# A change to a kernel

A Trainium2 kernel in Tile for eight cores. Each change is traced through the code before it is run; then its result is given, and at the end why.

## The inputs

From the reference program:

~~~python
D_MODEL = 2048
BATCH = 1
SEQ = 256
DEPTH = 1
N_META = 16
GRID_W = 64
ROW_WIN = 8
COL_WIN = 16
NA_HEAD_DIM = 64
NA_WIDTH = D_MODEL // 2
NA_HEADS = NA_WIDTH // NA_HEAD_DIM
SSM_WIDTH = D_MODEL // 2
SSM_GROUP = 16
SSM_GROUPS = SSM_WIDTH // SSM_GROUP
SSM_STATE = 64
DT_MIN = 1e-3
DT_MAX = 1e-1
D_FF = ((8 * D_MODEL // 3 + 255) // 256) * 256
CONV_W = 3
RMS_EPS = 1e-6
IN_SPLITS = [NA_WIDTH, 2 * NA_WIDTH, 3 * NA_WIDTH, 3 * NA_WIDTH + SSM_WIDTH,
             3 * NA_WIDTH + SSM_WIDTH + D_MODEL]
IN_COLS = 3 * NA_WIDTH + SSM_WIDTH + 2 * D_MODEL
kernel_name = "hybrid_natten_s5_convffn_encoder"
~~~

The reference program's inputs, by name, type and shape, before any split over the cores:

~~~text
x: bfloat16 [1, 256, 2048]
meta_tokens: bfloat16 [16, 2048]
norm1_g: bfloat16 [1, 2048]
w_in: bfloat16 [1, 2048, 8192]
na_rpb: bfloat16 [1, 16, 15, 31]
ssm_lam_re: bfloat16 [1, 2, 64, 64]
ssm_lam_im: bfloat16 [1, 2, 64, 64]
ssm_log_step: bfloat16 [1, 2, 64]
ssm_b_re: bfloat16 [1, 2, 64, 64, 16]
ssm_b_im: bfloat16 [1, 2, 64, 64, 16]
ssm_c_re: bfloat16 [1, 2, 64, 16, 64]
ssm_c_im: bfloat16 [1, 2, 64, 16, 64]
ssm_d: bfloat16 [1, 1024]
w_glu: bfloat16 [1, 1024, 1024]
w_proj_na: bfloat16 [1, 1024, 2048]
w_proj_ssm: bfloat16 [1, 1024, 2048]
w_out: bfloat16 [1, 2048, 2048]
norm2_g: bfloat16 [1, 2048]
w_up: bfloat16 [1, 2048, 11264]
conv_w: bfloat16 [1, 3, 5632]
conv_b: bfloat16 [1, 5632]
w_down: bfloat16 [1, 5632, 2048]
final_g: bfloat16 [2048]
~~~

## The kernel

This version passes the check below. Parts that the changes do not touch are left out, as marked.

~~~python
import math
from contextlib import ExitStack
import concourse.bass as bass
import concourse.tile as tile
from concourse import mybir
BF = mybir.dt.bfloat16
F32 = mybir.dt.float32
ACT = mybir.ActivationFunctionType
ALU = mybir.AluOpType
AX = mybir.AxisListType
ET = mybir.EngineType
D = 2048
L = 272
NM = 16
FFC = 704
EPS = 1e-6
NEG = -1e30
TC = 8
NCH = L // TC
TOK = [(0, NM), (NM, 128), (NM + 128, 128)]
C0 = 14
M2 = L - C0
TOK2 = [(0, 2), (2, 128), (130, 128)]
NP = 17
def input_shard_spec():
    s8 = ("core_a", "core_b", "hbm")
# ... lines 27 to 46 left out
def kernel(tc: tile.TileContext, ins: dict, outs: list) -> None:
    nc = tc.nc
    V, S, G, T, SP = nc.vector, nc.scalar, nc.gpsimd, nc.tensor, nc.sync
    RG = [list(range(8))]
    out2 = outs[0].rearrange("b l d -> (b l) d")
    pid = SP.partition_id()
    with (
        tc.sbuf_pool(name="sb", bufs=1) as sb,
        tc.tile_pool(name="ps", bufs=3, space=bass.MemoryType.PSUM) as psp,
    ):
        def ps(shape, dt=F32, name="pt", tag="P"):
            return psp.tile(shape, dt, name=name, tag=tag, bufs=2 if tag == "X" else 3)
        def tl(shape, dt, name, tag=None):
            return sb.tile(shape, dt, name=name, tag=tag or name)
        def after(dma, ins):
            tc.add_manual_dep(dma.ins, ins.ins.name,
                              mybir.DependencyInfo(mybir.DependencyClass.Sync, mybir.DependencyReason.DATA))
        yg = tl([128, 8, M2], BF, "yg")
        og = tl([128, 8, M2], BF, "og")
        zg = tl([128, 8, M2], BF, "zg")
        mg = [tl([128, 8, M2], BF, f"mg{i}") for i in range(2)]
        hg = [tl([128, 8, M2], BF, f"hg{i}") for i in range(2)]
        pg = tl([8, M2], F32, "pg")
        shared = [yg, og, zg, pg] + mg + hg
        with tc.collective(replica_groups=RG, shared_outs=[t[:] for t in shared], sems=len(shared)) as cc:
            slot = {id(t): s for t, s in zip(shared, cc.sems)}
            def gather(dst, src, pat):
                s = slot[id(dst)]
                inc = cc.remote_dma_broadcast_einops(dst[:], src, remote_sem=s, repeat=pat)
                trig_ = cc.last_trigger
                cc.wait_inc(s, inc, acquire=[dst[:]])
                return trig_
            manual = ExitStack()
# ... lines 80 to 92 left out
            xh = [tl([128, 2, 1024], BF, f"xh{i}") for i in range(2)]
            SP.dma_start(out=xm[:], in_=ins["meta_tokens"][:, :])
            for hf in range(2):
                SP.dma_start(out=xh[hf][:], in_=ins["x"][0, :, hf * 1024:(hf + 1) * 1024]
                             .rearrange("(t p) c -> p t c", p=128))
            def xsrc(c, f):
                if c == 0:
                    return xm[:, f * 128:(f + 1) * 128]
                return xh[f // 8][:, c - 1, (f % 8) * 128:(f % 8 + 1) * 128]
# ... lines 102 to 134 left out
            epsc = tl([128, 1], F32, "epsc")
            V.memset(epsc[:], EPS)
            onesf = tl([8, 128], F32, "onesf")
            V.memset(onesf[:], 1.0)
            isd = 1.0 / math.sqrt(D)
            wps_ = ps([128, 128], F32, "warm", tag="S")
# ... lines 141 to 160 left out
            def load_win(n, idx, cuts):
                t = tl([128, 16, 128], BF, "wi_" + n, tag=f"w4_{idx}")
                m = 16 // cuts
                for c in range(cuts):
                    SP.dma_start(out=t[:, c * m:(c + 1) * m, :],
                                 in_=w_in[c * m * 128:(c + 1) * m * 128, bass.ds(col[n], 128)]
                                 .rearrange("(t p) n -> p t n", p=128))
                wi[n] = t
# ... lines 169 to 189 left out
            wus = [None] * 8
            def load_wu(pieces, behind=None):
                for j, ah in pieces:
                    w, lo = (384, 0) if j < 4 else (320, 384)
                    kq = j % 4
                    if wus[j] is None:
                        wus[j] = tl([128, 2, 4, w], BF, f"wu{j}", tag=["xT", "xh0", "xh1", "hl", "fp", "gp", "wx", "hh"][j])
                    d_ = SP.dma_start(out=wus[j][:, ah],
                                      in_=w_up[kq * 512:(kq + 1) * 512, bass.ds(pid * FFC + ah * 5632 + lo, w)]
                                      .rearrange("(t p) n -> p t n", p=128))
                    if behind is not None:
                        after(d_, behind)
            def wup(k, ah, i):
                j, c = (k // 4, i) if i < 3 else (4 + k // 4, i - 3)
                return wus[j][:, ah, k % 4, c * 128:(c + 1) * 128]
            def rows_to_cols(vec, n, name):
                vps = ps([128, 96], BF, "vps", tag="S")
                T.transpose(vps[:, 0:n], vec[0:n, :], idb[0:n, 0:n])
                vf = tl([128, n], F32, name)
                V.tensor_copy(vf[:], vps[:, 0:n])
                return vf
# ... lines 211 to 230 left out
            NQ = 17 + NCH
# ... lines 232 to 235 left out
            MAGIC = 12582912.0
            TWO_PI = 6.283185
            phv = ph[:].rearrange("s d p k -> s (d p) k")
            trig, trc = [], []
            for nm, sh in [("sn", 0.0), ("cs", 0.25)]:
                rnd = tl([128, 8, NQ], F32, "rnd" + nm, tag="rnd")
                if sh:
                    V.tensor_scalar(out=phv, in0=phv, scalar1=sh, scalar2=None, op0=ALU.add)
                V.tensor_scalar(out=rnd[:], in0=phv, scalar1=MAGIC, scalar2=-MAGIC, op0=ALU.add, op1=ALU.add)
                V.tensor_tensor(out=rnd[:], in0=phv, in1=rnd[:], op=ALU.subtract)
                sc = -TWO_PI if nm == "sn" else TWO_PI
                t = tl([128, 8, 17], F32, nm)
                S.activation(out=t[:], in_=rnd[:, :, 0:17], func=ACT.Sin, scale=sc)
                trig.append(t)
                t = tl([128, 8, NCH], BF, nm + "c")
                S.activation(out=t[:], in_=rnd[:, :, 17:NQ], func=ACT.Sin, scale=sc)
                trc.append(t)
            sn, cs = trig
            snc, csc = trc
# ... lines 255 to 257 left out
            sqs = []
            def transposes(b):
                fs = range(3 * b, min(16, 3 * b + 3))
                xp = ps([128, 3, L], BF, "xp")
                for f in fs:
                    for c, (o, n) in enumerate(TOK):
                        T.transpose(xp[:, f - fs[0], o:o + n], xsrc(c, f), idb[0:n, 0:n])
                return xp, fs
            def evac(b, xp, fs):
                V.tensor_copy(xT[:, fs[0]:fs[-1] + 1, :], xp[:, 0:len(fs), :])
            def scaled(fs):
                for f in fs:
                    V.tensor_scalar(out=hh[:, f, :], in0=xT[:, f, :], scalar1=g1[:, f:f + 1],
                                    scalar2=None, op0=ALU.mult)
            def squares(b, fs):
                m = len(fs)
                sqx = tl([128, 3, L], BF, f"sqx{b}", tag=["pb0", "pb1", "tg0", "tg1", "tf0", "tf1"][b])
                sqs.append(sqx)
                x_ = xT[:, fs[0]:fs[0] + m, :]
                if b > 2:
                    S.activation(out=sqx[:, 0:m], in_=x_, func=ACT.Square)
                else:
                    G.tensor_tensor(out=sqx[:, 0:m], in0=x_, in1=x_, op=ALU.mult)
            pxf = tl([128, 2, 8, 8, 16], BF, "pxf")
            pxg = tl([128, 2, 8, 9, 16], BF, "pxg")
            def spread(px, lo, n, eng):
                for ri, x_ in enumerate((pr, pi)):
                    eng(px[:, ri], x_[:, :, lo:lo + n].unsqueeze(3).to_broadcast([128, 8, n, 16]))
            warm_ars = tl([128, 1], F32, "warm_ars")
            S.activation(out=warm_ars[:], in_=epsc[:], func=ACT.Abs_reciprocal_sqrt, bias=epsc[:])
            up_ = ps([128, L], tag="X")
            sums = ps([128, L], F32, "sums", tag="X")
            def u_mm(b):
                for f in range(3 * b, min(16, 3 * b + 3)):
                    T.matmul(up_[:], wi["u"][:, f, :], hh[:, f, :], start=(f == 0), stop=(f == 15))
            def sum_mm(b, first=False, last=False):
                m = min(16, 3 * b + 3) - 3 * b
                for f in range(m):
                    T.matmul(sums[:], onesb[:], sqs[b][:, f], start=(first and f == 0), stop=(last and f == m - 1))
            prev = None
            for b in range(6):
# ... lines 299 to 304 left out
                if b == 4:
                    sum_mm(0, first=True)
                if b == 5:
                    sum_mm(1)
                evac(b, *cur)
                if prev:
                    scaled(prev[1])
                prev = cur
                if b == 0:
                    msk = tl([128, 2], F32, "msk")
                    V.tensor_reduce(out=msk[:, 0:1], in_=idf[:].rearrange("s (a g c) -> s a g c", g=2, c=16)[:, :, 0, :],
                                    axis=AX.XY, op=ALU.add)
                    V.tensor_scalar(out=msk[:, 1:2], in0=msk[:, 0:1], scalar1=-1.0, scalar2=1.0, op0=ALU.mult, op1=ALU.add)
# ... lines 318 to 320 left out
                    V.tensor_tensor(out=pr[:], in0=magv, in1=cs[:], op=ALU.mult)
                    V.tensor_tensor(out=pi[:], in0=magv, in1=sn[:], op=ALU.mult)
                    spread(pxf, 0, 8, S.copy)
                squares(b, cur[1])
            scaled(prev[1])
            sum_mm(3)
            u_mm(4)
            sum_mm(2)
            sum_mm(4)
            u_mm(5)
            sum_mm(5, last=True)
# ... lines 332 to 339 left out
            for jj in range(4):
                G.tensor_copy(sel[:, jj, 96:128].rearrange("s (g c) -> s g c", g=2),
                              idb[:].rearrange("s (g k c) -> s g k c", g=2, k=4)[:, :, jj, :])
            spread(pxg, 8, 9, G.tensor_copy)
            l1 = tl([128, 2, 8], F32, "l1")
            for d in range(2):
                ix = 9 if d == 0 else 15
                V.tensor_scalar(out=l1[:, 0, 4 * d:4 * d + 4], in0=pr[:, 4 * d:4 * d + 4, ix], scalar1=-1.0, scalar2=None, op0=ALU.add)
                V.tensor_copy(l1[:, 1, 4 * d:4 * d + 4], pi[:, 4 * d:4 * d + 4, ix])
            den = tl([128, 8], F32, "den")
            t8 = tl([128, 8], F32, "t8")
            V.tensor_tensor(out=den[:], in0=lre, in1=lre, op=ALU.mult)
            V.tensor_tensor(out=t8[:], in0=lim, in1=lim, op=ALU.mult)
            V.tensor_tensor(out=den[:], in0=den[:], in1=t8[:], op=ALU.add)
            V.reciprocal(out=den[:], in_=den[:])
            ld = tl([128, 2, 8], F32, "ld")
            V.tensor_tensor(out=ld[:, 0], in0=lre, in1=den[:], op=ALU.mult)
            V.tensor_tensor(out=ld[:, 1], in0=lim, in1=den[:], op=ALU.mult)
            ka = tl([128, 2, 8], F32, "ka")
            kc = tl([128, 2, 8], F32, "kc")
            V.tensor_tensor(out=ka[:], in0=l1[:], in1=ld[:, 0:1].to_broadcast([128, 2, 8]), op=ALU.mult)
            V.tensor_tensor(out=kc[:], in0=l1[:], in1=ld[:, 1:2].to_broadcast([128, 2, 8]), op=ALU.mult)
            kr = tl([128, 8], F32, "kr")
            ki = tl([128, 8], F32, "ki")
            V.tensor_tensor(out=kr[:], in0=ka[:, 0], in1=kc[:, 1], op=ALU.subtract)
            V.tensor_tensor(out=ki[:], in0=ka[:, 1], in1=kc[:, 0], op=ALU.add)
            def low_pieces(f0):
                hx = tl([128, 2, L], F32, f"hx{f0}", tag=["ph", "rnd", "xh0", "xh1"][f0 // 2 % 4])
                for f in (f0, f0 + 1):
                    S.activation(out=hx[:, f - f0, :], in_=xT[:, f, :], func=ACT.Copy, scale=g1[:, f:f + 1])
                G.tensor_tensor(out=hl[:, f0:f0 + 2, :], in0=hx[:], in1=hh[:, f0:f0 + 2, :], op=ALU.subtract)
            def mms(p, w, r, start, stop, c0=0, ks=range(16)):
                for k in ks:
                    T.matmul(p[:], w(k), r[:, k, c0:L], start=(start and k == 0), stop=(stop and k == 15))
            def gate_mm(n, i, ks=range(16), p=None, tag="X"):
                if p is None:
                    p = ps([128, M2], tag=tag)
                mms(p, lambda k: gw[n, k // 8][:, k % 8, i * 128:(i + 1) * 128], hh, True, True, C0, ks)
                return p
            sg = {}
            def gate_in(n, i, p):
                gt = tl([128, M2], BF, f"gt{n}{i}")
                V.tensor_tensor(out=gt[:], in0=p[:], in1=r1b[:, C0:L], op=ALU.mult)
                S.activation(out=gt[:], in_=gt[:], func=ACT.Tanh, scale=0.5)
                sg[n, i] = gt
            def gate_out(n, i):
                sc = 0.5 if n == "gn" else 0.25
                V.tensor_scalar(out=sg[n, i][:], in0=sg[n, i][:], scalar1=sc, scalar2=sc, op0=ALU.mult, op1=ALU.add)
            low_pieces(0)
            r1b = tl([128, L], F32, "r1b")
            S.activation(out=r1b[:], in_=sums[:], func=ACT.Abs_reciprocal_sqrt, scale=1.0 / D, bias=epsc[:])
            bb = tl([128, 2, 8, 16], BF, "bb")
            b1 = tl([128, 2, 8, 16], F32, "b1")
# ... lines 393 to 396 left out
            V.tensor_tensor(out=bb[:, 0], in0=b1[:, 0], in1=b2[:, 1], op=ALU.add)
            V.tensor_tensor(out=bb[:, 1], in0=b2[:, 0], in1=b1[:, 1], op=ALU.subtract)
            r1t = tl([128, 3], F32, "r1t")
            rtp = ps([128, 4], F32, "rtp", tag="S")
            for c, (o, n) in enumerate(TOK):
                T.matmul(rtp[0:n, c:c + 1], r1b[0:1, o:o + n], onesf[0:1, 0:1], start=True, stop=True)
            vfd = rows_to_cols(vecd, 32, "vfd")
            g2 = vfd[:, 0:2]
            dgd = tl([128, 128], BF, "dgd")
            V.tensor_scalar(out=dgd[:], in0=idf[:], scalar1=vfd[:, 2:3], scalar2=None, op0=ALU.mult)
            low_pieces(2)
# ... lines 408 to 416 left out
            qp, kp = ps([128, L], name="qp"), ps([128, L], name="kp")
            mms(qp, lambda k: wi["q"][:, k, :], hh, True, False)
            def u4_copies(js):
                for p in range(4):
                    for jj in js:
                        o_, i_ = u4[32 * jj:32 * jj + 32, p, :], u[32 * p:32 * p + 32, jj::4]
                        (V.tensor_copy, S.copy, G.tensor_copy, G.tensor_copy)[jj](o_, i_)
            def products(px, n, nm, ri, terms):
                ts = []
                for q_, (x_, p_) in enumerate(terms):
                    t = tl([128, 8, n, 16], BF, f"{nm}{ri}{q_}", tag=f"{nm}{q_}")
                    V.tensor_tensor(out=t[:], in0=px[:, p_], in1=x_.unsqueeze(2).to_broadcast([128, 8, n, 16]), op=ALU.mult)
                    ts.append(t)
                return ts
# ... lines 431 to 433 left out
            def chunk_w(ri):
                ts = products(pxf, 8, "tf", ri, [(bb[:, 0], 0), (bb[:, 1], 1)] if ri == 0 else [(bb[:, 0], 1), (bb[:, 1], 0)])
                for g in range(2):
                    sl = slice(64 * g, 64 * g + 64)
                    V.tensor_tensor(out=fp[sl, ri, :, :, g, :], in0=ts[0][sl], in1=ts[1][sl],
                                    op=ALU.add if ri else ALU.subtract)
                for b8 in (2 * ri, 2 * ri + 1):
                    tp = ps([128, 8, 128], BF, "tp", tag="S")
                    for i in range(8):
                        ix = b8 * 8 + i
                        dp, j4 = (ix // 2) % 8, ix % 2
                        T.transpose(tp[:, i, :], fp[:, ri, dp, 4 * j4:4 * j4 + 4].rearrange("s j g c -> s (j g c)"), idb[:])
                    S.copy(out=wxv[:, b8 * 8:b8 * 8 + 8, :], in_=tp[:])
            low_pieces(4)
            chunk_w(0)
            u = tl([128, L], BF, "u")
            V.tensor_tensor(out=u[:], in0=up_[:], in1=r1b[:], op=ALU.mult)
            V.tensor_copy(r1t[0:NM, 0:1], rtp[0:NM, 0:1])
            V.tensor_copy(r1t[:, 1:3], rtp[:, 1:3])
            mms(kp, lambda k: wi["k"][:, k, :], hh, True, False)
            u4_copies([1])
            u4_copies([2, 3])
            low_pieces(6)
            low_pieces(8)
            chunk_w(1)
            u4_copies([0])
            vps_ = ps([128, L], name="vps_")
            mms(vps_, lambda k: wi["v"][:, k, :], hh, True, True)
            xps = [ps([128, 8, NCH], F32, f"xs{ri}", tag="S") for ri in range(2)]
            xsb = tl([128, 2, 8, NCH], BF, "xsb")
            def chunk_sum(ri):
                for dp in range(8):
                    for j4 in range(2):
                        T.matmul(xps[ri][:, dp, :], wx[:, ri, dp, j4, :], u4v[:, dp % 4, :, j4],
                                 start=(j4 == 0), stop=(j4 == 1))
                S.copy(out=xsb[:, ri], in_=xps[ri][:])
            chunk_sum(0)
            chunk_sum(1)
            vts = tl([128, L], BF, "vts", tag="pb1")
            S.copy(out=vts[:], in_=vps_[:])
            low_pieces(10)
            low_pieces(12)
            low_pieces(14)
            for ri in range(2):
# ... lines 478 to 490 left out
            for d in range(2):
                kps = ps([128, 9, 16], F32, "kps", tag="S")
                for p in range(4):
                    dp = d * 4 + p
                    for ri in range(2):
                        T.matmul(kps[32 * p:32 * p + 32, :, :],
                                 fp[:, ri, dp, 7 if d == 0 else 0].rearrange("s g c -> s (g c)"),
                                 gp[:, ri, dp].rearrange("s k c -> s (k c)"),
                                 start=(ri == 0), stop=(ri == 1), tile_position=(0, 32 * p))
                S.copy(out=kq_[:, d], in_=kps[:])
            gn0 = gate_mm("gn", 0)
            vt = tl([128, 3, 128], BF, "vt")
# ... lines 503 to 549 left out
            q = tl([128, L], F32, "q")
            V.scalar_tensor_tensor(out=q[:], in0=qp[:], scalar=0.125, in1=r1b[:], op0=ALU.mult, op1=ALU.mult)
            gate_in("gn", 0, gn0)
            kk = tl([128, L], F32, "kk")
# ... lines 554 to 559 left out
            def scores(i):
                h, qt = i // 2, i % 2
                hs = slice(64 * h, 64 * h + 64)
                qs = slice(NM + 128 * qt, NM + 128 * qt + 128)
                sp = ps([128, L], F32, "sp", tag="X" if i in (1, 2) else "S")
                T.matmul(sp[:], q[hs, qs], kk[hs, :], start=True, stop=False)
                T.matmul(sp[:, NM:L], idr[:], bt[:, h, 2 - 2 * qt:6 - 2 * qt, :].rearrange("s i c -> s (i c)"),
                         start=False, stop=True)
                sps[i] = sp
            def top(i):
                V.tensor_reduce(out=mx[:, i:i + 1], in_=sps[i][:], axis=AX.X, op=ALU.max, negate=True)
            def expo(i):
                pb = tl([128, L], BF, f"pb_{i}", tag=["pb0", "pb1", "zb", "xsb"][i])
                S.activation(out=pb[:], in_=sps[i][:], func=ACT.Exp, bias=mx[:, i:i + 1], accum_out=rs[:, i:i + 1])
                pbs[i] = pb
            def norm(i):
                V.reciprocal(out=rs[:, i:i + 1], in_=rs[:, i:i + 1])
                V.tensor_scalar(out=pbs[i][:], in0=pbs[i][:], scalar1=rs[:, i:i + 1], scalar2=None, op0=ALU.mult)
            def flip(i):
                h, qt = i // 2, i % 2
                if qt == 0:
                    tps[h] = ps([128, 3, 256], BF, "tpp")
                tp, tm = tps[h][:, 0:2], tps[h][0:NM, 2]
                pb = pbs[i]
                for kt in range(2):
                    T.transpose(tp[:, kt, 128 * qt:128 * qt + 128], pb[:, NM + 128 * kt:NM + 128 * kt + 128], idb[:])
                T.transpose(tm[:, 128 * qt:128 * qt + 128], pb[:, 0:NM], idb[:])
                if qt == 1:
                    V.tensor_copy(pt[:, h], tp)
                    S.copy(out=ptm[:, h], in_=tm)
# ... lines 590 to 629 left out
            gate_out("gn", 0)
# ... lines 631 to 635 left out
            gn1 = gate_mm("gn", 1, range(8), tag="P")
# ... lines 637 to 647 left out
            flip(1)
# ... lines 649 to 666 left out
            gate_mm("gn", 1, range(8, 16), gn1)
            gate_in("gn", 1, gn1)
# ... lines 669 to 684 left out
            gate_in("gs", 0, gate_mm("gs", 0))
            gate_in("gs", 1, gate_mm("gs", 1))
            gate_out("gn", 1)
            gate_out("gs", 0)
            gate_out("gs", 1)
            vfc = rows_to_cols(vecc, 32, "vfc")
            def cw(i, t, n=128):
                c = 5 * i + t if t < 5 else 20 + i
                return vfc[0:n, c:c + 1]
            mt_ = [tl([128, M2], F32, f"mt{i}") for i in range(2)]
            for i in range(2):
# ... lines 696 to 698 left out
                V.tensor_tensor(out=mt_[i][:], in0=yz[:], in1=sg["gs", i][:], op=ALU.mult)
            mxs = tl([128, 2, M2], BF, "mxs")
            for i in range(2):
# ... lines 702 to 705 left out
                V.tensor_tensor(out=t[:], in0=yn[:], in1=sg["gn", i][:], op=ALU.mult)
# ... lines 707 to 738 left out
            FO = [0, 1, 2, 3, 5, 4]
            wtl = tl([128, 16, 128], BF, "wtl", tag="xm")
            def up_w(i, half):
                if i == 5:
                    return lambda t: wtl[:, t]
                return lambda t: wup(t, half, i)
            def up_mm(p, sl, o_, j):
                for r in range(8):
                    T.matmul(p[:, 0:M2 - o_], sl(2 * r + j), hg[j][:, r, o_:M2], start=(j == 0 and r == 0),
                             stop=(j == 1 and r == 7))
            pa0, pg0 = ps([128, M2 - 1]), ps([128, M2 - 1], tag="X")
# ... lines 750 to 752 left out
            r2p = ps([128, M2], F32, "r2p", tag="S")
            T.matmul(r2p[:], onesf[:], pg[:], start=True, stop=True)
# ... lines 755 to 760 left out
        wd = [None] * 6
        wdv = ins["w_down"][0].rearrange("(r f) n -> f r n", f=FFC)
        def load_wd(pieces, behind):
            for i in pieces:
                n = 128 if i < 5 else 64
                t = tl([n, 8, 256], BF, f"wd{i}", tag=["w4_1", "w4_2", "w4_3", "w4_0", "tf0", "tf1"][i])
                after(SP.dma_start(out=t[:], in_=wdv[i * 128:i * 128 + n, :, :]), behind)
                wd[i] = t
        load_wd([0, 1, 2], i_p)
        ag = [tl([128 if i < 5 else 64, 8, 256], BF, f"ag{i}", tag=["yg", "og", "zg", "mg0", "mg1", "kb"][i]) for i in range(6)]
        fg = [tl([128, 8, 258], BF, f"fg{i}", tag=["pxf", "pxg"][i]) for i in range(2)]
        shared = ag + fg
        with tc.collective(replica_groups=RG, shared_outs=[t[:] for t in shared], sems=len(shared)) as cc:
            slot = {id(t): s for t, s in zip(shared, cc.sems)}
            for i in FO:
# ... lines 776 to 780 left out
                        pa, pgt = ps([128, M2 - 1]), ps([128, M2 - 1], tag="X")
# ... lines 782 to 788 left out
                    both = ps([128, M2 - 1], tag="X")
# ... lines 790 to 804 left out
                t_a = gather(ag[i], at[:], "R p f -> S p R f")
# ... lines 806 to 809 left out
            mo = tl([128, 2], F32, "mo")
            fpss = [ps([128, 256], F32, f"fps{tt}", tag="S") for tt in range(2)]
            with tc.manual_schedule(engines={ET.PE}):
# ... lines 813 to 817 left out
                for tt, i in [(0, i) for i in a_] + [(1, i) for i in a_[:2]] + [(0, z_)] + [(1, i) for i in a_[2:] + [z_]]:
                    n = 128 if i < 5 else 64
                    for r in range(8):
                        T.matmul(fpss[tt][:], ag[i][0:n, r, tt * 128:(tt + 1) * 128], wd[i][0:n, r, :],
                                 start=False, stop=(i == z_ and r == 7))
            for tt in range(2):
                fps = fpss[tt]
                fm = tl([128, 258], BF, f"fm{tt}", tag=f"mt{tt}")
                junk2 = tl([128, 256], BF, f"junk2{tt}", tag=f"mz{tt}")
                S.activation(out=junk2[:], in_=fps[:], func=ACT.Square, scale=isd,
                             accum_out=mo[:, tt:tt + 1])
                V.tensor_tensor(out=fm[:, 0:256], in0=fps[:], in1=gfb[:], op=ALU.mult)
                V.tensor_copy(fm[:, 256:257], mo[:, tt:tt + 1])
                V.tensor_tensor(out=fm[:, 257:258], in0=mo[:, tt:tt + 1], in1=fm[:, 256:257], op=ALU.subtract)
# ... lines 832 to 834 left out
                V.tensor_reduce(out=m3[:], in_=fg[tt][:, :, 256:258], axis=AX.XY, op=ALU.add)
                S.activation(out=r3[:], in_=m3[:], func=ACT.Abs_reciprocal_sqrt, bias=epsc[:])
                ot = tl([128, 8, 256], BF, f"ot{tt}", tag=f"w4_{4 + tt}")
                V.tensor_scalar(out=ot[:, 0:5], in0=fg[tt][:, 0:5, 0:256], scalar1=r3[:], scalar2=None, op0=ALU.mult)
                S.activation(out=ot[:, 5:8], in_=fg[tt][:, 5:8, 0:256], func=ACT.Copy, scale=r3[:])
# ... lines 840 to 843 left out
~~~

## The check

Each version is built for the chip and then run in the instruction-level simulator with its race detector on. The run must end, and the outputs must be finite and agree with the reference within bounds. A version can fail by a data race, a semaphore race, a deadlock, NaN or inf, wrong values, a read of memory that it has not written, or a refusal by the build. The simulator fills memory that was never written with NaN and refuses most reads of bytes that still belong to an earlier tile. Tile gives a tile its slot at its first write; tiles of one tag take their slots in the order in which the code first writes them, while other ready work may be reordered; a deadlock over slots is found when the kernel is built. The race detector takes semaphore waits and drains, with what follows from them, as order. Queue order serves between TensorE's matmuls and transposes, except in the row-tile case below; on another engine it does not order a compute instruction's write after an earlier compute instruction's read, whatever the distance. It also counts as data races, when nothing orders them, two engines on one PSUM bank and 32-partition quadrant, reads included; two matmuls from different row tiles of one tiling mode into one bank and quadrant; and two Pool instructions in which different Q7 cores both read or both write the same 16 partitions, the cores being counted from each operand's start partition. A wait on an engine's compute instruction covers its earlier compute instructions. Most reads of SBUF or PSUM bytes last written under another tensor's name are refused, padding included.

## Change 1, to the kernel above

~~~diff
--- before.py
+++ after.py
@@ -70,9 +70,9 @@
         shared = [yg, og, zg, pg] + mg + hg
         with tc.collective(replica_groups=RG, shared_outs=[t[:] for t in shared], sems=len(shared)) as cc:
             slot = {id(t): s for t, s in zip(shared, cc.sems)}
-            def gather(dst, src, pat):
+            def gather(dst, src, pat, **kw):
                 s = slot[id(dst)]
-                inc = cc.remote_dma_broadcast_einops(dst[:], src, remote_sem=s, repeat=pat)
+                inc = cc.remote_dma_broadcast_einops(dst[:], src, remote_sem=s, repeat=pat, **kw)
                 trig_ = cc.last_trigger
                 cc.wait_inc(s, inc, acquire=[dst[:]])
                 return trig_
@@ -92,6 +92,8 @@
             xm = tl([NM, D], BF, "xm")
             xh = [tl([128, 2, 1024], BF, f"xh{i}") for i in range(2)]
             SP.dma_start(out=xm[:], in_=ins["meta_tokens"][:, :])
+            xm8 = tl([128, 256], BF, "xm8")
+            SP.dma_start(out=xm8[:], in_=ins["meta_tokens"][:, :].rearrange("t (e f) -> (t e) f", e=8))
             for hf in range(2):
                 SP.dma_start(out=xh[hf][:], in_=ins["x"][0, :, hf * 1024:(hf + 1) * 1024]
                              .rearrange("(t p) c -> p t c", p=128))
@@ -134,7 +136,7 @@
             V.tensor_copy(idr[:].rearrange("p (r c) -> p r c", r=2), idb[:].rearrange("p (r c) -> p r c", r=2)[:, :, ::-1])
             epsc = tl([128, 1], F32, "epsc")
             V.memset(epsc[:], EPS)
-            onesf = tl([8, 128], F32, "onesf")
+            onesf = tl([128, 128], F32, "onesf")
             V.memset(onesf[:], 1.0)
             isd = 1.0 / math.sqrt(D)
             wps_ = ps([128, 128], F32, "warm", tag="S")
@@ -237,11 +239,28 @@
             TWO_PI = 6.283185
             phv = ph[:].rearrange("s d p k -> s (d p) k")
             trig, trc = [], []
+            ssq = tl([128, 5], F32, "ssq")
+            def square(i, x_):
+                junk = tl([128, 1024], BF, f"sqx{i}", tag=f"tf{i % 2}")
+                S.activation(out=junk[:, 0:x_.shape[-1]], in_=x_, func=ACT.Square, accum_out=ssq[:, i:i + 1])
+            den = tl([128, 8], F32, "den")
+            t8 = tl([128, 8], F32, "t8")
+            ld = tl([128, 2, 8], F32, "ld")
+            fill = iter([
+                lambda: V.tensor_tensor(out=den[:], in0=lre, in1=lre, op=ALU.mult),
+                lambda: V.tensor_tensor(out=t8[:], in0=lim, in1=lim, op=ALU.mult),
+                lambda: V.tensor_tensor(out=den[:], in0=den[:], in1=t8[:], op=ALU.add),
+                lambda: V.reciprocal(out=den[:], in_=den[:]),
+                lambda: V.tensor_tensor(out=ld[:, 0], in0=lre, in1=den[:], op=ALU.mult),
+                lambda: V.tensor_tensor(out=ld[:, 1], in0=lim, in1=den[:], op=ALU.mult)])
+            next(fill)()
             for nm, sh in [("sn", 0.0), ("cs", 0.25)]:
                 rnd = tl([128, 8, NQ], F32, "rnd" + nm, tag="rnd")
                 if sh:
                     V.tensor_scalar(out=phv, in0=phv, scalar1=sh, scalar2=None, op0=ALU.add)
+                next(fill)()
                 V.tensor_scalar(out=rnd[:], in0=phv, scalar1=MAGIC, scalar2=-MAGIC, op0=ALU.add, op1=ALU.add)
+                next(fill)()
                 V.tensor_tensor(out=rnd[:], in0=phv, in1=rnd[:], op=ALU.subtract)
                 sc = -TWO_PI if nm == "sn" else TWO_PI
                 t = tl([128, 8, 17], F32, nm)
@@ -250,12 +269,15 @@
                 t = tl([128, 8, NCH], BF, nm + "c")
                 S.activation(out=t[:], in_=rnd[:, :, 17:NQ], func=ACT.Sin, scale=sc)
                 trc.append(t)
+                if nm == "sn":
+                    square(0, xm8[:])
+                    square(1, xh[0][:, 0, :])
+            next(fill)()
             sn, cs = trig
             snc, csc = trc
             xT = tl([128, 16, L], BF, "xT")
             hh = tl([128, 16, L], BF, "hh")
             hl = tl([128, 16, L], BF, "hl")
-            sqs = []
             def transposes(b):
                 fs = range(3 * b, min(16, 3 * b + 3))
                 xp = ps([128, 3, L], BF, "xp")
@@ -269,15 +291,6 @@
                 for f in fs:
                     V.tensor_scalar(out=hh[:, f, :], in0=xT[:, f, :], scalar1=g1[:, f:f + 1],
                                     scalar2=None, op0=ALU.mult)
-            def squares(b, fs):
-                m = len(fs)
-                sqx = tl([128, 3, L], BF, f"sqx{b}", tag=["pb0", "pb1", "tg0", "tg1", "tf0", "tf1"][b])
-                sqs.append(sqx)
-                x_ = xT[:, fs[0]:fs[0] + m, :]
-                if b > 2:
-                    S.activation(out=sqx[:, 0:m], in_=x_, func=ACT.Square)
-                else:
-                    G.tensor_tensor(out=sqx[:, 0:m], in0=x_, in1=x_, op=ALU.mult)
             pxf = tl([128, 2, 8, 8, 16], BF, "pxf")
             pxg = tl([128, 2, 8, 9, 16], BF, "pxg")
             def spread(px, lo, n, eng):
@@ -285,15 +298,15 @@
                     eng(px[:, ri], x_[:, :, lo:lo + n].unsqueeze(3).to_broadcast([128, 8, n, 16]))
             warm_ars = tl([128, 1], F32, "warm_ars")
             S.activation(out=warm_ars[:], in_=epsc[:], func=ACT.Abs_reciprocal_sqrt, bias=epsc[:])
+            square(2, xh[0][:, 1, :])
+            square(3, xh[1][:, 0, :])
+            square(4, xh[1][:, 1, :])
             up_ = ps([128, L], tag="X")
             sums = ps([128, L], F32, "sums", tag="X")
+            s8 = tl([128, NM], F32, "s8")
             def u_mm(b):
                 for f in range(3 * b, min(16, 3 * b + 3)):
                     T.matmul(up_[:], wi["u"][:, f, :], hh[:, f, :], start=(f == 0), stop=(f == 15))
-            def sum_mm(b, first=False, last=False):
-                m = min(16, 3 * b + 3) - 3 * b
-                for f in range(m):
-                    T.matmul(sums[:], onesb[:], sqs[b][:, f], start=(first and f == 0), stop=(last and f == m - 1))
             prev = None
             for b in range(6):
                 cur = transposes(b)
@@ -302,15 +315,13 @@
                         T.matmul(wps_[:], wrm[:], wrm[:], start=True, stop=True)
                 else:
                     u_mm(b - 2)
-                if b == 4:
-                    sum_mm(0, first=True)
-                if b == 5:
-                    sum_mm(1)
                 evac(b, *cur)
                 if prev:
                     scaled(prev[1])
                 prev = cur
                 if b == 0:
+                    V.tensor_reduce(out=s8[:], in_=idf[:].rearrange("s (t e) -> s t e", e=8), axis=AX.X, op=ALU.add)
+                if b == 1:
                     msk = tl([128, 2], F32, "msk")
                     V.tensor_reduce(out=msk[:, 0:1], in_=idf[:].rearrange("s (a g c) -> s a g c", g=2, c=16)[:, :, 0, :],
                                     axis=AX.XY, op=ALU.add)
@@ -320,15 +331,32 @@
                     pi = tl([128, 8, 17], F32, "pi")
                     V.tensor_tensor(out=pr[:], in0=magv, in1=cs[:], op=ALU.mult)
                     V.tensor_tensor(out=pi[:], in0=magv, in1=sn[:], op=ALU.mult)
-                    spread(pxf, 0, 8, S.copy)
-                squares(b, cur[1])
+                    spread(pxf, 0, 8, G.tensor_copy)
+                if b == 2:
+                    l1 = tl([128, 2, 8], F32, "l1")
+                    for d in range(2):
+                        ix = 9 if d == 0 else 15
+                        V.tensor_scalar(out=l1[:, 0, 4 * d:4 * d + 4], in0=pr[:, 4 * d:4 * d + 4, ix], scalar1=-1.0, scalar2=None, op0=ALU.add)
+                        V.tensor_copy(l1[:, 1, 4 * d:4 * d + 4], pi[:, 4 * d:4 * d + 4, ix])
+                if b == 3:
+                    ka = tl([128, 2, 8], F32, "ka")
+                    kc = tl([128, 2, 8], F32, "kc")
+                    V.tensor_tensor(out=ka[:], in0=l1[:], in1=ld[:, 0:1].to_broadcast([128, 2, 8]), op=ALU.mult)
+                    V.tensor_tensor(out=kc[:], in0=l1[:], in1=ld[:, 1:2].to_broadcast([128, 2, 8]), op=ALU.mult)
+                    kr = tl([128, 8], F32, "kr")
+                    ki = tl([128, 8], F32, "ki")
+                    V.tensor_tensor(out=kr[:], in0=ka[:, 0], in1=kc[:, 1], op=ALU.subtract)
+                    V.tensor_tensor(out=ki[:], in0=ka[:, 1], in1=kc[:, 0], op=ALU.add)
             scaled(prev[1])
-            sum_mm(3)
+            ss2 = tl([128, 2], F32, "ss2")
+            V.tensor_tensor(out=ss2[:], in0=ssq[:, 1:3], in1=ssq[:, 3:5], op=ALU.add)
+            sdg = tl([128, L], F32, "sdg", tag="sqx_d")
+            V.tensor_scalar(out=sdg[:, 0:NM], in0=s8[:], scalar1=ssq[:, 0:1], scalar2=None, op0=ALU.mult)
+            for c in range(2):
+                V.tensor_scalar(out=sdg[:, NM + 128 * c:NM + 128 * c + 128], in0=idf[:], scalar1=ss2[:, c:c + 1],
+                                scalar2=None, op0=ALU.mult)
             u_mm(4)
-            sum_mm(2)
-            sum_mm(4)
             u_mm(5)
-            sum_mm(5, last=True)
             cm = tl([128, 2, 2, 2, 64], BF, "cm")
             for g in range(2):
                 S.activation(out=cm[:, :, :, g, :], in_=craw[:], func=ACT.Copy, scale=msk[:, g:g + 1])
@@ -341,32 +369,14 @@
                 G.tensor_copy(sel[:, jj, 96:128].rearrange("s (g c) -> s g c", g=2),
                               idb[:].rearrange("s (g k c) -> s g k c", g=2, k=4)[:, :, jj, :])
             spread(pxg, 8, 9, G.tensor_copy)
-            l1 = tl([128, 2, 8], F32, "l1")
-            for d in range(2):
-                ix = 9 if d == 0 else 15
-                V.tensor_scalar(out=l1[:, 0, 4 * d:4 * d + 4], in0=pr[:, 4 * d:4 * d + 4, ix], scalar1=-1.0, scalar2=None, op0=ALU.add)
-                V.tensor_copy(l1[:, 1, 4 * d:4 * d + 4], pi[:, 4 * d:4 * d + 4, ix])
-            den = tl([128, 8], F32, "den")
-            t8 = tl([128, 8], F32, "t8")
-            V.tensor_tensor(out=den[:], in0=lre, in1=lre, op=ALU.mult)
-            V.tensor_tensor(out=t8[:], in0=lim, in1=lim, op=ALU.mult)
-            V.tensor_tensor(out=den[:], in0=den[:], in1=t8[:], op=ALU.add)
-            V.reciprocal(out=den[:], in_=den[:])
-            ld = tl([128, 2, 8], F32, "ld")
-            V.tensor_tensor(out=ld[:, 0], in0=lre, in1=den[:], op=ALU.mult)
-            V.tensor_tensor(out=ld[:, 1], in0=lim, in1=den[:], op=ALU.mult)
-            ka = tl([128, 2, 8], F32, "ka")
-            kc = tl([128, 2, 8], F32, "kc")
-            V.tensor_tensor(out=ka[:], in0=l1[:], in1=ld[:, 0:1].to_broadcast([128, 2, 8]), op=ALU.mult)
-            V.tensor_tensor(out=kc[:], in0=l1[:], in1=ld[:, 1:2].to_broadcast([128, 2, 8]), op=ALU.mult)
-            kr = tl([128, 8], F32, "kr")
-            ki = tl([128, 8], F32, "ki")
-            V.tensor_tensor(out=kr[:], in0=ka[:, 0], in1=kc[:, 1], op=ALU.subtract)
-            V.tensor_tensor(out=ki[:], in0=ka[:, 1], in1=kc[:, 0], op=ALU.add)
-            def low_pieces(f0):
+            def low_pieces(f0, pool=False):
                 hx = tl([128, 2, L], F32, f"hx{f0}", tag=["ph", "rnd", "xh0", "xh1"][f0 // 2 % 4])
-                for f in (f0, f0 + 1):
-                    S.activation(out=hx[:, f - f0, :], in_=xT[:, f, :], func=ACT.Copy, scale=g1[:, f:f + 1])
+                if pool:
+                    G.tensor_tensor(out=hx[:], in0=xT[:, f0:f0 + 2, :], in1=g1[:, f0:f0 + 2].unsqueeze(2).to_broadcast([128, 2, L]),
+                                    op=ALU.mult)
+                else:
+                    for f in (f0, f0 + 1):
+                        S.activation(out=hx[:, f - f0, :], in_=xT[:, f, :], func=ACT.Copy, scale=g1[:, f:f + 1])
                 G.tensor_tensor(out=hl[:, f0:f0 + 2, :], in0=hx[:], in1=hh[:, f0:f0 + 2, :], op=ALU.subtract)
             def mms(p, w, r, start, stop, c0=0, ks=range(16)):
                 for k in ks:
@@ -386,8 +396,17 @@
                 sc = 0.5 if n == "gn" else 0.25
                 V.tensor_scalar(out=sg[n, i][:], in0=sg[n, i][:], scalar1=sc, scalar2=sc, op0=ALU.mult, op1=ALU.add)
             low_pieces(0)
+            low_pieces(2)
+            qp, kp = ps([128, L], name="qp"), ps([128, L], name="kp")
+            mms(qp, lambda k: wi["q"][:, k, :], hh, True, False)
+            T.matmul(sums[:], onesf[:], sdg[:], start=True, stop=True)
             r1b = tl([128, L], F32, "r1b")
             S.activation(out=r1b[:], in_=sums[:], func=ACT.Abs_reciprocal_sqrt, scale=1.0 / D, bias=epsc[:])
+            r1t = tl([128, 3], F32, "r1t")
+            rtp = ps([NM, 1], F32, "rtp", tag="S")
+            T.matmul(rtp[:], s8[:], ssq[:, 0:1], start=True, stop=True)
+            S.activation(out=r1t[0:NM, 0:1], in_=rtp[:], func=ACT.Abs_reciprocal_sqrt, scale=1.0 / D, bias=epsc[0:NM, :])
+            S.activation(out=r1t[:, 1:3], in_=ss2[:], func=ACT.Abs_reciprocal_sqrt, scale=1.0 / D, bias=epsc[:])
             bb = tl([128, 2, 8, 16], BF, "bb")
             b1 = tl([128, 2, 8, 16], F32, "b1")
             b2 = tl([128, 2, 8, 16], F32, "b2")
@@ -396,15 +415,6 @@
                                 in1=k_[:].unsqueeze(1).unsqueeze(3).to_broadcast([128, 2, 8, 16]), op=ALU.mult)
             V.tensor_tensor(out=bb[:, 0], in0=b1[:, 0], in1=b2[:, 1], op=ALU.add)
             V.tensor_tensor(out=bb[:, 1], in0=b2[:, 0], in1=b1[:, 1], op=ALU.subtract)
-            r1t = tl([128, 3], F32, "r1t")
-            rtp = ps([128, 4], F32, "rtp", tag="S")
-            for c, (o, n) in enumerate(TOK):
-                T.matmul(rtp[0:n, c:c + 1], r1b[0:1, o:o + n], onesf[0:1, 0:1], start=True, stop=True)
-            vfd = rows_to_cols(vecd, 32, "vfd")
-            g2 = vfd[:, 0:2]
-            dgd = tl([128, 128], BF, "dgd")
-            V.tensor_scalar(out=dgd[:], in0=idf[:], scalar1=vfd[:, 2:3], scalar2=None, op0=ALU.mult)
-            low_pieces(2)
             ct = tl([128, 2, 8, 16], BF, "ct")
             cps = ps([128, 4, 128], BF, "cps", tag="S")
             for ri in range(2):
@@ -414,8 +424,9 @@
                 sl = slice(64 * g, 64 * g + 64)
                 S.copy(ct[sl].rearrange("s r dp c -> s (r dp) c"),
                               cps[sl].rearrange("s rd (p g c) -> s (rd p) g c", g=2, c=16)[:, :, g, :])
-            qp, kp = ps([128, L], name="qp"), ps([128, L], name="kp")
-            mms(qp, lambda k: wi["q"][:, k, :], hh, True, False)
+            mms(kp, lambda k: wi["k"][:, k, :], hh, True, False)
+            low_pieces(4)
+            low_pieces(6, pool=True)
             def u4_copies(js):
                 for p in range(4):
                     for jj in js:
@@ -444,17 +455,17 @@
                         dp, j4 = (ix // 2) % 8, ix % 2
                         T.transpose(tp[:, i, :], fp[:, ri, dp, 4 * j4:4 * j4 + 4].rearrange("s j g c -> s (j g c)"), idb[:])
                     S.copy(out=wxv[:, b8 * 8:b8 * 8 + 8, :], in_=tp[:])
-            low_pieces(4)
             chunk_w(0)
             u = tl([128, L], BF, "u")
             V.tensor_tensor(out=u[:], in0=up_[:], in1=r1b[:], op=ALU.mult)
-            V.tensor_copy(r1t[0:NM, 0:1], rtp[0:NM, 0:1])
-            V.tensor_copy(r1t[:, 1:3], rtp[:, 1:3])
-            mms(kp, lambda k: wi["k"][:, k, :], hh, True, False)
+            vfd = rows_to_cols(vecd, 32, "vfd")
+            g2 = vfd[:, 0:2]
+            dgd = tl([128, 128], BF, "dgd")
+            V.tensor_scalar(out=dgd[:], in0=idf[:], scalar1=vfd[:, 2:3], scalar2=None, op0=ALU.mult)
             u4_copies([1])
             u4_copies([2, 3])
-            low_pieces(6)
             low_pieces(8)
+            low_pieces(10)
             chunk_w(1)
             u4_copies([0])
             vps_ = ps([128, L], name="vps_")
@@ -471,7 +482,6 @@
             chunk_sum(1)
             vts = tl([128, L], BF, "vts", tag="pb1")
             S.copy(out=vts[:], in_=vps_[:])
-            low_pieces(10)
             low_pieces(12)
             low_pieces(14)
             for ri in range(2):
@@ -498,7 +508,6 @@
                                  gp[:, ri, dp].rearrange("s k c -> s (k c)"),
                                  start=(ri == 0), stop=(ri == 1), tile_position=(0, 32 * p))
                 S.copy(out=kq_[:, d], in_=kps[:])
-            gn0 = gate_mm("gn", 0)
             vt = tl([128, 3, 128], BF, "vt")
             vtp = ps([128, 3, 128], BF, "vtp", tag="S")
             for c, (o, n) in enumerate(TOK):
@@ -549,7 +558,6 @@
             mms(kp, lambda k: wi["k"][:, k, :], hl, False, True)
             q = tl([128, L], F32, "q")
             V.scalar_tensor_tensor(out=q[:], in0=qp[:], scalar=0.125, in1=r1b[:], op0=ALU.mult, op1=ALU.mult)
-            gate_in("gn", 0, gn0)
             kk = tl([128, L], F32, "kk")
             V.tensor_tensor(out=kk[:], in0=kp[:], in1=r1b[:], op=ALU.mult)
             mx = tl([128, 5], F32, "mx")
@@ -627,13 +635,12 @@
             scores(1)
             scores(2)
             scores(3)
-            gate_out("gn", 0)
             top(0)
             top(1)
             top(2)
             top(3)
             expo(0)
-            gn1 = gate_mm("gn", 1, range(8), tag="P")
+            gn0 = gate_mm("gn", 0, tag="P")
             norm(0)
             expo(1)
             flip(0)
@@ -645,6 +652,7 @@
                 T.matmul(gl[:], wglu[:, r, :], yg[:, r, :], start=(r == 0), stop=(r == 7))
             norm(2)
             norm(3)
+            gate_in("gn", 0, gn0)
             flip(1)
             smp = ps([64, NM], F32, "smp", tag="S")
             for h in range(2):
@@ -664,8 +672,7 @@
             load_wu([(0, 0)], i_z)
             flip(2)
             flip(3)
-            gate_mm("gn", 1, range(8, 16), gn1)
-            gate_in("gn", 1, gn1)
+            gn1 = gate_mm("gn", 1, range(8))
             tmm = ps([NM, 64], BF, "tmm", tag="S")
             T.transpose(tmm[:], pm[:], idb[0:64, 0:64])
             pmt = tl([NM, 64], BF, "pmt")
@@ -682,23 +689,24 @@
             i_o = V.tensor_copy(o[:], op_[:, C0:L])
             t_o = gather(og, o[:], "R p f -> S p R f")
             load_wu([(0, 1), (3, 0)], i_o)
+            gate_mm("gn", 1, range(8, 16), gn1)
+            gate_in("gn", 1, gn1)
             gate_in("gs", 0, gate_mm("gs", 0))
             gate_in("gs", 1, gate_mm("gs", 1))
-            gate_out("gn", 1)
-            gate_out("gs", 0)
-            gate_out("gs", 1)
+            for n_ in ("gn", "gs"):
+                for i in range(2):
+                    gate_out(n_, i)
             vfc = rows_to_cols(vecc, 32, "vfc")
             def cw(i, t, n=128):
                 c = 5 * i + t if t < 5 else 20 + i
                 return vfc[0:n, c:c + 1]
             mt_ = [tl([128, M2], F32, f"mt{i}") for i in range(2)]
+            mxs = tl([128, 2, M2], BF, "mxs")
             for i in range(2):
                 yz = ps([128, M2])
                 for r in range(8):
                     T.matmul(yz[:], wps[:, r, i * 128:(i + 1) * 128], zg[:, r, :], start=(r == 0), stop=(r == 7))
                 V.tensor_tensor(out=mt_[i][:], in0=yz[:], in1=sg["gs", i][:], op=ALU.mult)
-            mxs = tl([128, 2, M2], BF, "mxs")
-            for i in range(2):
                 yn = ps([128, M2])
                 for r in range(8):
                     T.matmul(yn[:], wpn[:, r, i * 128:(i + 1) * 128], og[:, r, :], start=(r == 0), stop=(r == 7))
@@ -751,7 +759,7 @@
             up_mm(pg0, up_w(0, 1), 2, 0)
             up_mm(pa0, up_w(0, 0), 1, 1)
             r2p = ps([128, M2], F32, "r2p", tag="S")
-            T.matmul(r2p[:], onesf[:], pg[:], start=True, stop=True)
+            T.matmul(r2p[:], onesf[0:8, :], pg[:], start=True, stop=True)
             r2b = tl([128, M2], F32, "r2b")
             S.activation(out=r2b[:], in_=r2p[:], func=ACT.Abs_reciprocal_sqrt, bias=epsc[:])
             up_mm(pg0, up_w(0, 1), 2, 1)
@@ -762,13 +770,17 @@
         wdv = ins["w_down"][0].rearrange("(r f) n -> f r n", f=FFC)
         def load_wd(pieces, behind):
             for i in pieces:
-                n = 128 if i < 5 else 64
-                t = tl([n, 8, 256], BF, f"wd{i}", tag=["w4_1", "w4_2", "w4_3", "w4_0", "tf0", "tf1"][i])
-                after(SP.dma_start(out=t[:], in_=wdv[i * 128:i * 128 + n, :, :]), behind)
+                t = tl([128, 8 if i < 5 else 4, 256], BF, f"wd{i}", tag=["w4_1", "w4_2", "w4_3", "w4_0", "tf0", "tf1"][i])
+                if i < 5:
+                    after(SP.dma_start(out=t[:], in_=wdv[i * 128:i * 128 + 128, :, :]), behind)
+                else:
+                    for r in range(8):
+                        after(SP.dma_start(out=t[16 * r:16 * r + 16], in_=wdv[640:704, r, :].rearrange("(a b) n -> b a n", b=16)),
+                              behind)
                 wd[i] = t
         load_wd([0, 1, 2], i_p)
-        ag = [tl([128 if i < 5 else 64, 8, 256], BF, f"ag{i}", tag=["yg", "og", "zg", "mg0", "mg1", "kb"][i]) for i in range(6)]
-        fg = [tl([128, 8, 258], BF, f"fg{i}", tag=["pxf", "pxg"][i]) for i in range(2)]
+        ag = [tl([128, 8 if i < 5 else 4, 256], BF, f"ag{i}", tag=["yg", "og", "zg", "mg0", "mg1", "kb"][i]) for i in range(6)]
+        fg = [tl([128, 8, 129], F32, f"fg{i}", tag=["pxf", "pxg"][i]) for i in range(2)]
         shared = ag + fg
         with tc.collective(replica_groups=RG, shared_outs=[t[:] for t in shared], sems=len(shared)) as cc:
             slot = {id(t): s for t, s in zip(shared, cc.sems)}
@@ -802,12 +814,14 @@
                 S.activation(out=cv[:], in_=cv[:], func=ACT.Gelu_apprx_tanh)
                 at = tl([n, 256], BF, f"at{i}", tag=["q", "kk", "r1b", "gtgs0", "gtgn0", "gtgn1"][i])
                 i_a = V.tensor_tensor(out=at[:], in0=cv[:], in1=gv[:], op=ALU.mult)
-                t_a = gather(ag[i], at[:], "R p f -> S p R f")
+                if i < 5:
+                    gather(ag[i], at[:], "R p f -> S p R f")
+                else:
+                    gather(ag[i], at[:], "R (a b) f -> S (R b) a f", sizes={"a": 4})
                 if i < 2:
                     load_wd([[3, 4], [5]][i], i_a)
             S.activation(out=warm_ars[:], in_=epsc[:], func=ACT.Abs_reciprocal_sqrt, bias=epsc[:])
             manual.close()
-            mo = tl([128, 2], F32, "mo")
             fpss = [ps([128, 256], F32, f"fps{tt}", tag="S") for tt in range(2)]
             with tc.manual_schedule(engines={ET.PE}):
                 for tt in range(2):
@@ -816,27 +830,24 @@
                                  start=(j == 0), stop=False)
                 a_, z_ = FO[:-1], FO[-1]
                 for tt, i in [(0, i) for i in a_] + [(1, i) for i in a_[:2]] + [(0, z_)] + [(1, i) for i in a_[2:] + [z_]]:
-                    n = 128 if i < 5 else 64
-                    for r in range(8):
-                        T.matmul(fpss[tt][:], ag[i][0:n, r, tt * 128:(tt + 1) * 128], wd[i][0:n, r, :],
+                    for r in range(8 if i < 5 else 4):
+                        T.matmul(fpss[tt][:], ag[i][:, r, tt * 128:(tt + 1) * 128], wd[i][:, r, :],
                                  start=False, stop=(i == z_ and r == 7))
             for tt in range(2):
                 fps = fpss[tt]
-                fm = tl([128, 258], BF, f"fm{tt}", tag=f"mt{tt}")
+                fm = tl([128, 129], F32, f"fm{tt}", tag=f"mt{tt}")
                 junk2 = tl([128, 256], BF, f"junk2{tt}", tag=f"mz{tt}")
                 S.activation(out=junk2[:], in_=fps[:], func=ACT.Square, scale=isd,
-                             accum_out=mo[:, tt:tt + 1])
-                V.tensor_tensor(out=fm[:, 0:256], in0=fps[:], in1=gfb[:], op=ALU.mult)
-                V.tensor_copy(fm[:, 256:257], mo[:, tt:tt + 1])
-                V.tensor_tensor(out=fm[:, 257:258], in0=mo[:, tt:tt + 1], in1=fm[:, 256:257], op=ALU.subtract)
+                             accum_out=fm[:, 128:129])
+                V.tensor_tensor(out=fm[:, 0:128].bitcast(BF), in0=fps[:], in1=gfb[:], op=ALU.mult)
                 gather(fg[tt], fm[:], "R p f -> S p R f")
                 m3 = tl([128, 1], F32, f"m3{tt}")
                 r3 = tl([128, 1], F32, f"r3{tt}")
-                V.tensor_reduce(out=m3[:], in_=fg[tt][:, :, 256:258], axis=AX.XY, op=ALU.add)
+                V.tensor_reduce(out=m3[:], in_=fg[tt][:, :, 128:129], axis=AX.XY, op=ALU.add)
                 S.activation(out=r3[:], in_=m3[:], func=ACT.Abs_reciprocal_sqrt, bias=epsc[:])
                 ot = tl([128, 8, 256], BF, f"ot{tt}", tag=f"w4_{4 + tt}")
-                V.tensor_scalar(out=ot[:, 0:5], in0=fg[tt][:, 0:5, 0:256], scalar1=r3[:], scalar2=None, op0=ALU.mult)
-                S.activation(out=ot[:, 5:8], in_=fg[tt][:, 5:8, 0:256], func=ACT.Copy, scale=r3[:])
+                V.tensor_scalar(out=ot[:, 0:5], in0=fg[tt][:, 0:5, 0:128].bitcast(BF), scalar1=r3[:], scalar2=None, op0=ALU.mult)
+                S.activation(out=ot[:, 5:8], in_=fg[tt][:, 5:8, 0:128].bitcast(BF), func=ACT.Copy, scale=r3[:])
                 rows = slice(tt * 128, (tt + 1) * 128)
                 SP.dma_start(out=out2[rows, 0:1280], in_=ot[:, 0:5].rearrange("p r n -> p (r n)"))
                 SP.dma_start(out=out2[rows, 1280:2048], in_=ot[:, 5:8].rearrange("p r n -> p (r n)"))
~~~

### Trace

1. Hunks in order.
 - `gather` takes `**kw`.
 - `xm8` [128,256] BF is loaded by SP.
 - `onesf` grows from 8 to 128 partitions.
 - `ssq`, `square` (junk in tags tf0/tf1), `den`, `t8`, `ld` and the `fill` iterator enter the trig loop.
 - `squares`, `sqs`, `sum_mm` go. `s8`, `ss2`, `sdg` (tag sqx_d) come.
 - `msk` moves to b==1, `l1` to b==2, `ka`..`ki` to b==3; `spread(pxf…)` moves to Pool.
 - `low_pieces` gains a Pool form; its calls move up.
 - `sums` becomes one fp32 matmul after the `qp` pass; `r1t` comes from `rtp` [16,1] and `ss2`. The `kp` pass moves up; `vfd`, `g2`, `dgd` move down.
 - `gn0` moves to tag P, `gn1` to tag X; gate calls move; the yz/yn loops merge.
 - `r2p` uses `onesf[0:8, :]`.
 - `wd5`/`ag5` become [128,4,256]; `fg`/`fm` become F32 with 129 columns; `mo` goes.

2. The new sum of squares. `xm8` is `meta_tokens` as "(t e) f" with e=8, so partition 8t+e holds 256 elements of token t, and `square(0, …)` leaves a partial sum in `ssq[:, 0]`. `s8` sums `idf` over e, so `s8[s, t]` is 1 where s//8 == t. The column sum of `s8*ssq[:,0]` over 128 partitions is the total for token t.
 For x, columns 1 and 2 are `xh[0]` with c=0 and 1; columns 3 and 4 are `xh[1]` with c=0 and 1. `ss2 = ssq[:,1:3] + ssq[:,3:5]` pairs c0 with c0 and c1 with c1. `sdg` puts diagonals at columns 16..143 and 144..271. All 272 columns are written, and the all-ones matmul gives every partition the same totals as before.

3. Is `rtp` right? `T.matmul(rtp[:], s8[:], ssq[:, 0:1])` has K=128, M=16, N=1, giving token sums on partitions 0..15. The activation uses `epsc[0:NM, :]`, also 16 partitions, and the same scale 1/D. `r1t[:,1:3]` is taken from `ss2`, per-token on partitions. This matches TOK order. Rows 16..127 of column 0 stay unwritten, as they were when the removed copy wrote only `r1t[0:NM, 0:1]`; the readers of `r1t` lie in left-out lines.

4. Is `fill` exhausted exactly? One call before the loop, two in each of two trips, one after: six calls, six lambdas. The order is den, t8, den+t8, reciprocal, ld0, ld1, so each input is written by the call before it. `lre` and `lim` must exist by then; their definition is left out. `ld` is complete before b==3 reads it, `pr`/`pi` (b==1) precede `l1` (b==2), and `msk` precedes `cm`. Nothing printed reads one of these early.

5. Junk slots: sqx0, 2, 4 take tf0 and sqx1, 3 take tf1, 2048 bytes each, equal to a `tf` product of 8*8*16*2 bytes. No one reads the junk, so each slot is freed by the activation itself. `chunk_w` products follow, then `wpn` and `wps`, and then `wd4`/`wd5`. No tile waits on a later instruction.

6. Space. Added: `xm8` 512 bytes, `sdg` 1088, `s8` 64 and small columns. `onesf` keeps 512 bytes, since a tile's row costs the same on every partition. The `sqx` tiles of 1632 bytes leave pb0 and pb1, where printed users need 544. The growth is small or negative.

7. `low_pieces(6, pool=True)`: Pool reads `xT` and `g1`, writes `hx6`, then subtracts `hh`. All operands start at partition 0, so each core works on its own 16 partitions throughout. `g1` is used elsewhere as a per-partition scale; its tile is left out, but the printed `rows_to_cols` returns an SBUF tile, and what Pool cannot touch by the Trainium skill's PSUM page is PSUM. Slots: hx4 takes xh0 and hx6 takes xh1, whose last readers, the transposes and `square(1..4)`, stand earlier. hx8 follows hx0 in ph, hx10 hx2 in rnd, hx12 hx4, hx14 hx6; the freeing subtract is always earlier.

8. Do Pool's `u4_copies` conflict with their neighbours on the Q7 cores? They touch `u` and `u4`, in 32-partition blocks always served from a start at 32p or 32jj. Any one block of `u` or `u4` sees the same two cores each time. The subtracts before and after touch `hx`, `hh`, `hl`, other bytes. `spread(pxf, …, G.tensor_copy)` starts at 0 on both sides and touches 128 partitions by identity. No common bytes are shared by different cores.

9. PSUM tag X, two slots: `up_`, `sums`, then sp1 and sp2, then `gn1`. `sums` is read by `r1b` at once; `up_` is read by `u` before any score. `gn1` opens after `flip(3)`, when `expo(1)` and `expo(2)` have read theirs. It stays open across `tmm` (S) and `op_` (tag left out); even one X tile there has the second slot. `gate_in("gn", 1, gn1)` precedes both gs tiles. `gn1` starts at k=0 and stops at k=15 in its own bank, so the zero-region rule of the Trainium skill's PSUM page is not touched.

10. Tag P, three slots: six `xp`, `qp`, `kp`, `vps_`, then `gn0`, tpp for h=0, `gl`, tpp for h=1. `gn0` stands where `gn1` stood with the same tag, and is released earlier, after `norm(3)`. In the merged loop yz0, yn0, yz1, yn1 each have a consumer before the next pair. `rtp`, `cps`, `tp`, `vps` in S are each read soon after. Slot waits all point backwards.

11. `dgd` and `g2` now come after `chunk_w(0)`. The lines passed over include `ct`, the `cps` transposes, the `kp` pass and product helpers; no printed line among them reads either name. `kp` moves before `chunk_w(0)` and needs only `wi["k"]` and `hh`. It is opened with stop False and closed by the `hl` pass, as before.

12. The last ff piece. "R (a b) f -> S (R b) a f" with a=4 gives b=16, so `ag[5][16R+b, a]` holds row 16a+b of core R's 64. `wd5[16r+b, a]` is loaded from `wdv[640:704, r]` with "(a b) n -> b a n", the same row. Eight loads fill all 128 partitions. The matmul runs r over 0..3 for i=5; `z_` is `FO[-1]` = 4, so the stop at r == 7 still occurs. The DMA page of the Trainium skill warns that an SBUF side stepping partitions in a later dim mis-addresses; how the einops call splits "(a b)" of the source is not shown, so only the requested mapping can be checked, and it agrees.

13. The final gather. `fm` F32 [128,129] is 516 bytes, as 258 BF were; columns 0..127 viewed as BF are 256 elements written by VectorE, and column 128 by the accumulator output. Every byte is written before the gather. `fg` rows are 516 bytes too, 4128 per partition. `m3` adds eight F32 values where it added hi and lo halves, the same total. `mo` has no printed reader left.

14. `onesf[0:8, :]` against `pg` [8, M2] keeps K=8; an unsliced use elsewhere would not, but none is printed.

15. Weighing: no certain fault is met. The riskiest new access is the `ag[5]` gather with split partitions, closed for values by the matching "(a b) n -> b a n" load and left open only in the unseen splitting. Next is the life of `gn1` in tag X, closed by `gate_in("gn", 1, gn1)` standing before the gs tiles. The forecast is that it passes.

Verdict before the run: it passes the check (chance of passing: 80 in 100).

### Result

The version passed the check.

## Why change 1 passed

A near version produced NaN or inf:

~~~text
concourse.bass_interp.WorkerFailure: Worker process crashed during simulation: 5 (exit code 1), 6 (exit code 1), 8 (exit code 1)
Worker 5 raised bass_rust.NonfiniteError: fm0_1648 has 2 nan elements, 0.006056201550387597%
(The other workers' errors are in this exception's `raised`, and on stderr.)
~~~

From that version to this one:

~~~diff
--- before.py
+++ after.py
@@ -781,5 +781,5 @@
         load_wd([0, 1, 2], i_p)
         ag = [tl([128, 8 if i < 5 else 4, 256], BF, f"ag{i}", tag=["yg", "og", "zg", "mg0", "mg1", "kb"][i]) for i in range(6)]
-        fg = [tl([128, 8, 258], BF, f"fg{i}", tag=["pxf", "pxg"][i]) for i in range(2)]
+        fg = [tl([128, 8, 129], F32, f"fg{i}", tag=["pxf", "pxg"][i]) for i in range(2)]
         shared = ag + fg
         with tc.collective(replica_groups=RG, shared_outs=[t[:] for t in shared], sems=len(shared)) as cc:
@@ -836,17 +836,17 @@
             for tt in range(2):
                 fps = fpss[tt]
-                fm = tl([128, 258], BF, f"fm{tt}", tag=f"mt{tt}")
+                fm = tl([128, 129], F32, f"fm{tt}", tag=f"mt{tt}")
                 junk2 = tl([128, 256], BF, f"junk2{tt}", tag=f"mz{tt}")
                 S.activation(out=junk2[:], in_=fps[:], func=ACT.Square, scale=isd,
-                             accum_out=fm[:, 256:258].bitcast(F32))
-                V.tensor_tensor(out=fm[:, 0:256], in0=fps[:], in1=gfb[:], op=ALU.mult)
+                             accum_out=fm[:, 128:129])
+                V.tensor_tensor(out=fm[:, 0:128].bitcast(BF), in0=fps[:], in1=gfb[:], op=ALU.mult)
                 gather(fg[tt], fm[:], "R p f -> S p R f")
                 m3 = tl([128, 1], F32, f"m3{tt}")
                 r3 = tl([128, 1], F32, f"r3{tt}")
-                V.tensor_reduce(out=m3[:], in_=fg[tt][:].rearrange("p r n -> p (r n)").bitcast(F32)[:, 128::129], axis=AX.X, op=ALU.add)
+                V.tensor_reduce(out=m3[:], in_=fg[tt][:, :, 128:129], axis=AX.XY, op=ALU.add)
                 S.activation(out=r3[:], in_=m3[:], func=ACT.Abs_reciprocal_sqrt, bias=epsc[:])
                 ot = tl([128, 8, 256], BF, f"ot{tt}", tag=f"w4_{4 + tt}")
-                V.tensor_scalar(out=ot[:, 0:5], in0=fg[tt][:, 0:5, 0:256], scalar1=r3[:], scalar2=None, op0=ALU.mult)
-                S.activation(out=ot[:, 5:8], in_=fg[tt][:, 5:8, 0:256], func=ACT.Copy, scale=r3[:])
+                V.tensor_scalar(out=ot[:, 0:5], in0=fg[tt][:, 0:5, 0:128].bitcast(BF), scalar1=r3[:], scalar2=None, op0=ALU.mult)
+                S.activation(out=ot[:, 5:8], in_=fg[tt][:, 5:8, 0:128].bitcast(BF), func=ACT.Copy, scale=r3[:])
                 rows = slice(tt * 128, (tt + 1) * 128)
                 SP.dma_start(out=out2[rows, 0:1280], in_=ot[:, 0:5].rearrange("p r n -> p (r n)"))
~~~

The place where the near version broke is the float32 mean square that shares `fm` with bf16 data. The near version kept `fm` as `tl([128, 258], BF, ...)` and wrote the sum with `accum_out=fm[:, 256:258].bitcast(F32)`. Its message fits: 2 of 128 × 258 = 33,024 elements is 0.006056 percent, so `fm0` was judged as bf16. The two elements are low halves of float32 sums. Those 16 bits are arbitrary mantissa bits, and 254 of 65,536 patterns are bf16 NaN: about 0.5 expected over 128 rows, so some workers fail and others do not. The message does not name the columns; the diff fixes them by elimination, since the version that passed computes columns 0 to 255 and the sums by the same arithmetic and finds no NaN in either.

The deciding rule comes from the message, read with the code: most operand reads are checked for finite values in the dtype of the view through which the operand is read, which for `gather(fg[tt], fm[:], ...)` is the declared dtype, as it reads `fm` without a bitcast, not in the view that wrote it.

`fm = tl([128, 129], F32, ...)` and `fg` in F32 are safe in both parts. Column 128 is a true float32. Columns 0 to 127 pair two bf16 values, and a float32 takes its exponent from its upper half, so finite bf16 values never make a NaN. The bytes are the same, 516 per row, and the `bitcast(BF)` readers recover the 256 values. By the code the near version's bytes hold the same float32; no run of either version on a chip is shown. The kernel before the change split the sum into bf16 high and low parts, both ordinary numbers.

The trace in hindsight. The forecast was right. Step 13 decided this place: it checked bytes, views and the eight-value sum, but never asked how a tile of mixed content is judged for NaN, so the real risk stayed unclosed. Step 14 is false: of unsliced uses of `onesf` it says "none is printed", yet `T.matmul(sums[:], onesf[:], sdg[:], ...)` is printed, with K=128. It is correct because `sdg` has 128 partitions. Step 4 is loose where it says that each input is written by the call before it: the third call reads `den` from the first and the sixth reads `den` from the fourth, and the order still holds. Step 2's "same totals as before" holds only up to rounding, since the removed `sqx` tiles rounded each square to bf16 before the sum. Steps 3, 4, 7, 9 and 10 rested partly on left-out lines, and step 12 on the unseen splitting of "(a b)"; the pass settles that in the simulator. Step 8 closed on different bytes, while the check words its Pool rule by partitions; the pass shows no report but not which reading holds.

To carry over. When a change packs two dtypes into one tile through `bitcast`, check that every bit pattern is finite in the dtype of each view through which it is read: bf16 pairs are safe when read as float32, but a float32's low half is not safe when read as bf16.
